# A change to a kernel

A Trainium2 kernel in raw Bass. Each change is traced through the code before it is run; then its result is given, and at the end why.

## The inputs

From the reference program:

~~~python
D_MODEL = 1024
BATCH = 1
SEQ = 256
DEPTH = 2
N_META = 16
N_HEADS = 16
N_KV_HEADS = 4
HEAD_DIM = 64
GROUP = N_HEADS // N_KV_HEADS
WINDOW = 128
BLOCK = 128
ATTN_SCALE = 1.0 / math.sqrt(HEAD_DIM)
Q_DIM = N_HEADS * HEAD_DIM
KV_DIM = N_KV_HEADS * HEAD_DIM
QKV_DIM = Q_DIM + 2 * KV_DIM
NEG_INF = -1e30
NUM_BUCKETS = 32
MAX_EXACT = NUM_BUCKETS // 2
MAX_DISTANCE = 128
RWKV_HEAD = 64
RWKV_HEADS = D_MODEL // RWKV_HEAD
D_DECAY_LORA = 64
D_AAA_LORA = 64
D_GATE_LORA = 160
GN_EPS = 64e-5
D_FF = int(round(8 * D_MODEL / 3 / 256)) * 256
N_EXPERTS = 8
TOP_K = 2
D_FF_EXPERT = 7 * D_MODEL // 2
ALPHA = (2 * DEPTH) ** 0.25
BETA = (8 * DEPTH) ** -0.25
LN_EPS = 1e-5
N_ATTN = (DEPTH + 1) // 2
N_RWKV = DEPTH // 2
kernel_name = "hybrid_swa_sink_rwkv7_moe_deepnorm"
~~~

The reference program's inputs, by name, type and shape:

~~~text
x: float32 [1, 256, 1024]
meta_tokens: float32 [16, 1024]
rel_bias: float32 [32, 16]
ln_mix_g: float32 [2, 1024]
ln_mix_b: float32 [2, 1024]
ln_ffn_g: float32 [2, 1024]
ln_ffn_b: float32 [2, 1024]
attn_w_qkv: float32 [1, 1024, 1536]
attn_b_qkv: float32 [1, 1536]
attn_sinks: float32 [1, 16]
attn_w_o: float32 [1, 1024, 1024]
rwkv_mu: float32 [1, 6, 1024]
rwkv_w0: float32 [1, 1024]
rwkv_w1: float32 [1, 1024, 64]
rwkv_w2: float32 [1, 64, 1024]
rwkv_a0: float32 [1, 1024]
rwkv_a1: float32 [1, 1024, 64]
rwkv_a2: float32 [1, 64, 1024]
rwkv_g1: float32 [1, 1024, 160]
rwkv_g2: float32 [1, 160, 1024]
rwkv_k_k: float32 [1, 1024]
rwkv_k_a: float32 [1, 1024]
rwkv_r_k: float32 [1, 16, 64]
rwkv_w_rkv: float32 [1, 3, 1024, 1024]
rwkv_lnx_g: float32 [1, 1024]
rwkv_lnx_b: float32 [1, 1024]
rwkv_w_o: float32 [1, 1024, 1024]
ffn_w_gu: float32 [1, 1024, 5632]
ffn_w_down: float32 [1, 2816, 1024]
moe_router: float32 [1, 1024, 8]
moe_w_gu: float32 [1, 8, 1024, 7168]
moe_w_down: float32 [1, 8, 3584, 1024]
~~~

## The kernel

This version passes the check below. Parts that the changes do not touch are left out, as marked.

~~~python
from contextlib import ExitStack
import numpy as np
import concourse.bass as bass
from concourse import mybir
from concourse.alu_op_type import AluOpType as ALU
F32, I32 = mybir.dt.float32, mybir.dt.int32
F32R = mybir.dt.float32r
ACT = mybir.ActivationFunctionType
AX = mybir.AxisListType
P = 128
D = 1024
KC = D // P
N_META, SEQ = 16, 256
T = N_META + SEQ
HEADS, KV_HEADS, HD = 16, 4, 64
WINDOW = 128
D_FF, D_FFE, EXPERTS = 2816, 3584, 8
FT, FTE = D_FF // P, D_FFE // P
ALPHA = 4 ** 0.25
LN_EPS, GN_EPS = 1e-5, 64e-5
DECAY = float(np.exp(-0.5))
# ... lines 22 to 28 stand in the diff
SL_O2 = SL_RKV + 12
# ... lines 30 to 38 stand in the diff
N_CH = -(-T // CH)
LEVELS = [2, 4, 8, 16, 32]
VECS = ["g0", "b0", "g1", "b1", "g2", "b2", "g3", "b3", "mu_r", "mu_k", "mu_v", "mu_w", "mu_a", "mu_g",
        "w0", "a0", "k_k", "k_a", "r_k", "lnx_g", "lnx_b", "b_q"]
VCOL = {n: KC * i for i, n in enumerate(VECS)}
VCOL["b_k"] = KC * len(VECS)
N_VEC = KC * len(VECS) + 2
def recurrence_order():
    def halves(names, c, i=0):
        return [(x, c, i, g) for x in names for g in range(2)]
    parts = {}
# ... lines 50 to 85 left out
GROUP = 512
GROUPS = D_FFE // GROUP
SL_GROUP = 4
CAP = 96
# ... lines 90 to 102 left out
MASKS = ["low2", "low2T", "upper_eq", "upper"] + [f"off{b}" for b in LEVELS] + ["eye64"]
def build(nc, A, OUT):
    ctx = ExitStack()
    with ctx:
        def sb(name, shape, dtype=F32):
            return ctx.enter_context(nc.sbuf_tensor(name, shape, dtype))
        def sem(name):
            return ctx.enter_context(nc.semaphore(name))
# ... lines 111 to 114 left out
        z_r, sq_r = sb("z_rounded", [P, KC, T], F32R), sb("sq_rounded", [P, KC, T], F32R)
        rstd = sb("rstd", [P, T])
        eye = sb("eye", [P, P])
# ... lines 118 to 120 left out
        vec = sb("vec", [P, N_VEC])
# ... lines 122 to 125 left out
        def rounded(name, start, shape):
            with ExitStack() as place:
                if start:
                    place.enter_context(nc.sbuf_tensor(f"before_{name}", [P, start], F32R))
                return place.enter_context(nc.sbuf_tensor(name, shape, F32R))
        PS = ctx.enter_context(nc.psum_tensor("PS", [P, 8, 512], F32))
        scratch = nc.dram_tensor("bias_lines", (HEADS, 2 * LINE), F32, kind="Internal").ap()
        def carve(start, *shape, memory=arena):
            n = int(np.prod(shape))
            assert start + n <= memory.shape[1], (start, shape)
# ... lines 136 to 142 stand in the diff
        from_head = carve(len(MASKS) * CH + KC * HEADS, KC, P, memory=spare)[0:HEADS]
        def columns_of(l):
            return slice(N_META if l == 3 else 0, T)
        def v_of(name, m):
# ... lines 147 to 158 stand in the diff
        onehot = carve(19046, 2 * LINE)
# ... lines 160 to 174 stand in the diff
        h_lo = rounded("h_lo", 2 * FT * T + KC * T, [P, KC, T])
        FREE = 2 * (FT + KC) * T
        sg = carve(FREE, T)
        gu = carve(FREE + T, T)
# ... lines 179 to 198 left out
        out_hi = rounded("out_hi", 2176, [P, KC, T])
        out_lo = rounded("out_lo", 4352, [P, KC, T])
# ... lines 201 to 220 left out
        w_hi = sb("w_hi", [P, 2, TILES * P], F32R)
        w_lo = sb("w_lo", [P, 2, TILES * P], F32R)
# ... lines 223 to 236 left out
        before = next_of(EXPERTS, EXPERTS)
# ... lines 238 to 251 left out
        hi_set, slab_taken = sem("slab_rounded"), sem("slab_split")
        hi_free, slab_used = sem("rounded_weights_used"), sem("slab_multiplied")
        h_hi_set, h_split = sem("h_rounded"), sem("h_split")
        dense_sig, dense_gate, gu_free = sem("dense_sigmoid"), sem("dense_gate"), sem("dense_hidden")
        dense_hi, dense_split = sem("dense_hidden_rounded"), sem("dense_hidden_split")
        mix_hi_set, mix_split = sem("mix_rounded"), sem("mix_split")
        out_hi_set, out_split = sem("rwkv_out_rounded"), sem("rwkv_out_split")
        gated = sem("expert_sigmoids")
        rows_set, gate_used = sem("hidden_rows_set"), sem("gate_times_sigmoid")
        hidT_ps, hid_hi_set, hid_split = sem("hidden_T_in_psum"), sem("rounded_hidden_set"), sem("hidden_split")
# ... lines 262 to 268 stand in the diff
        s_router = sem("router_loaded")
        s_line_ps = sem("bias_line_in_psum")
        s_line = sem("bias_line_kept")
        s_line_out = sem("bias_line_stored")
        s_bias = [sem(f"bias{t}_loaded") for t in range(len(Q_TILES))]
        s_ones = sem("ones_row_set")
        qkv_kept = sem("qkv_kept")
        sc_ps, sc_dve = sem("scores_in_psum"), sem("scores_dve_steps")
        sc_exp, sc_norm = sem("probs_exponentiated"), sem("probs_normalised")
        nrm = sem("norm_steps")
        pT_ps, pT_kept = sem("probs_T_in_psum"), sem("probs_T_kept")
        o_ps, o_kept, o_split = sem("attn_out_in_psum"), sem("attn_out_rounded"), sem("attn_out_split")
# ... lines 281 to 301 left out
        block = ctx.enter_context(nc.Block())
        @block.sync
        def _(sp):
            sp.dma_start(rbias[0:33, :], A["rel_bias"]).then_inc(s_attn, 16)
# ... lines 306 to 311 stand in the diff
                    sp.wait_ge(slab_taken, SLOTS * i + (j - SLOTS + 1))
                    sp.dma_start(ring[:, j:j + 1, :],
                                 A["slabs"][bass.ds(SLOTS * i + j, 1), :, :].rearrange("s p c -> p s c"))\
                      .then_inc(loaded[j], 16)
            for n in range(N_SLABS // SLOTS * SLOTS, N_SLABS):
                sp.wait_ge(slab_taken, n - SLOTS + 1)
                sp.dma_start(ring[:, n % SLOTS, :], A["slabs"][n, :, :]).then_inc(loaded[n % SLOTS], 16)
            sp.wait_ge(rt_dve, RT_FLAG)
            with sp.If(sp.value_load(flag[0:1, 0:1]) > 0):
                with sp.Fori(0, PASSES - 1) as i:
                    with sp.Fori(0, EXPERTS * SL_EXPERT // SLOTS) as c:
                        for j in range(SLOTS):
                            n = N_SLABS + j
                            sp.wait_ge(slab_taken, EXPERTS * SL_EXPERT * i + SLOTS * c + (n - SLOTS + 1))
                            sp.dma_start(ring[:, n % SLOTS:n % SLOTS + 1, :],
                                         A["slabs"][bass.ds(SLOTS * c + (SL_MOE + j), 1), :, :]
                                         .rearrange("s p c -> p s c")).then_inc(loaded[n % SLOTS], 16)
            sp.wait_ge(ln_act[3], LN_READY + 7)
            sp.dma_start(OUT, h[:, :, N_META:T]).then_inc(s_out, 16)
            sp.wait_ge(s_out, 16)
        @block.gpsimd
# ... lines 333 to 356 stand in the diff
            pool.dma_start(g2[:, :, :], A["lora2"][:, 1:3, :]).then_inc(s_lora2, 16)
            pool.wait_ge(slab_used, SL_MOE)
            pool.dma_start(router[:, :, :], A["router"]).then_inc(s_router, 16)
            pool.dma_start(before[:, :, :], A["before"]).then_inc(s_router, 16)
            pool.dma_start(places, A["places"][:, 0:PASSES * CAP + P]).then_inc(s_router, 16)
            pool.dma_start(ones[:, :], A["places"][:, PASSES * CAP + P:]).then_inc(s_router, 16)
        @block.tensor
        def _(pe):
            def products(n, b, width, pieces, tokens_stay=False, before=None):
                def mm(out, w, x, start, stop):
                    return pe.matmul(out, x, w, start=start, stop=stop) if tokens_stay else \
                        pe.matmul(out, w, x, start=start, stop=stop)
                pe.wait_ge(hi_set, n + 1)
                for i, (c, hi, lo, out, start, stop) in enumerate(pieces):
                    if before is not None:
                        before(i)
                    w = w_hi[:, b, width * c:width * (c + 1)]
                    mm(out, w, hi, start, False)
                    last = mm(out, w, lo, False, False)
                last.then_inc(hi_free, 1)
                pe.wait_ge(slab_taken, n + 1)
                for c, hi, lo, out, start, stop in pieces:
                    last = mm(out, w_lo[:, b, width * c:width * (c + 1)], hi, False, stop)
                last.then_inc(slab_used, 1)
            def linear(base, outs, chunks, x_hi, x_lo, ready, kept=None, before_out=0):
                for n in range(base, base + outs * chunks // TILES):
                    tiles = [divmod((n - base) * TILES + t, chunks) for t in range(TILES)]
                    def before(t):
                        m, k = tiles[t]
# ... lines 386 to 392 stand in the diff
                cols = columns_of(l)
                if l == 3:
                    pe.wait_ge(z_whole, 1)
                for k in range(KC):
# ... lines 397 to 406 left out
            pe.wait_ge(s_attn, 32)
            for i in range(3):
                n = min(512, 2 * LINE - 512 * i)
# ... lines 410 to 480 stand in the diff
                    def before(t):
                        if t == 0:
                            pe.wait_ge(gu_free, 2 * j + (f + 1))
                        if f == 0 and t < 8:
                            pe.wait_ge(h_split, KC + t + 1)
                    products(2 * j + (SL_GU + f), (SL_GU + f) % 2, P,
# ... lines 487 to 493 stand in the diff
                pe.wait_ge(mixed, k + 1)
                for c0, n, b in ((128, 128, 2), (256, 32, 3)):
                    mm = pe.matmul(PS[0:n, b, 0:T], lora1[:, k, c0:c0 + n], mix_g[:, k, :],
# ... lines 497 to 511 left out
            for i, (name, m) in enumerate(ITEMS):
                at = slice(P * m, P * (m + 1))
# ... lines 514 to 541 left out
            for i in range(3):
                for n in range(SL_RKV + 4 * i, SL_RKV + 4 * (i + 1)):
                    base = SL_RKV + 4 * i
                    def before(t):
                        m, k = divmod((n - base) * TILES + t, KC)
                        if k == 0:
                            if i == 0:
                                bank_free(len(ITEMS) + m)
                            elif i == 1:
                                pe.wait_ge(rkv_kept, m + 1)
                            elif m < 4:
                                pe.wait_ge(rkv_kept, 8 + m + 1)
                            elif m < 6:
                                pe.wait_ge(r_kept, m - 1)
                            else:
                                pe.wait_ge(pre_dve, PRE["kk1"])
                        if m == 0:
                            pe.wait_ge(mix_split, 8 * i + k + 1)
                    products(n, n % 2, P, [(t, mix_hi[i][:, k, :], mix_lo[i][:, k, :],
                                            PS[:, R_BANK[m] if i == 2 else m, 0:T], k == 0, k == KC - 1)
                                           for t in range(TILES) for m, k in [divmod((n - base) * TILES + t, KC)]],
                             before=before)
# ... lines 564 to 582 left out
            def per_head(g, b, n_out, width, *pairs, col=0):
                for m in range(4 * g, 4 * g + 4):
                    at = col + CH * (m - 4 * g)
# ... lines 586 to 611 left out
            order, _, DV = recurrence_order()
# ... lines 613 to 616 left out
            for part, c, *level in order:
                n, q = tokens_of(c), c % 2
                last = len(levels_of(c)) - 1
                if part == "first":
                    A, B, K, V = (by_feature(x, c) for x in (kk, a_, k_, v_))
# ... lines 622 to 673 left out
                elif part == "s":
                    for g in range(2):
                        per_head(g, 6, 64, CH, (by_token(bnat[q], c, CH), by_token(sam, c, CH)),
                                 (by_token(knat[q], c, CH), by_token(vnat[q], c, CH)))
# ... lines 678 to 684 stand in the diff
            def tokens_at(t):
                return slice(N_META + P * t, N_META + P * (t + 1))
            for t in range(TT):
# ... lines 688 to 734 left out
            def scatter(q, e, part):
                pe.wait_ge(yn_split, 2 * q + (part + 1))
# ... lines 737 to 743 left out
            def expert(o, q, e):
# ... lines 745 to 759 left out
                for i in range(SL_EXPERT):
                    g, part = i // SL_GROUP, i % SL_GROUP
                    at = slice(CAP * e, CAP * (e + 1))
# ... lines 763 to 804 left out
        def _(act):
            def round_slab(n):
                act.wait_ge(loaded[n % SLOTS], 16 * (n // SLOTS + 1))
                if n >= 2:
                    act.wait_ge(hi_free, n - 1)
                    act.wait_ge(slab_taken, n - 1)
                act.activation(w_hi[:, n % 2, :], ring[:, n % SLOTS, :], ACT.Copy).then_inc(hi_set, 1)
            def layer_norm(l):
# ... lines 813 to 818 left out
                for k in range(KC):
# ... lines 820 to 822 left out
                    if l == 0:
                        act.activation(h_hi[:, k, :], z[:, k, :], ACT.Identity, bias=v_of(f"b{l}", k))\
                           .then_inc(h_hi_set, 1)
            act.wait_ge(s_h0, 16)
            for k in range(KC):
# ... lines 828 to 875 stand in the diff
            def round_hidden(f):
                act.wait_ge(gu_free, f + 3)
                act.activation(dh_hi[:, f, :], dh[:, f % 2, :], ACT.Copy).then_inc(dense_hi, 1)
            for f in range(FT):
                round_slab(SL_GU + f + 2)
                act.wait_ge(slab_used, SL_GU + f + 1)
# ... lines 882 to 890 left out
            def round_mix(i, ks):
                for k in ks:
                    act.wait_ge(mixed, 24 + 8 * i + k + 1)
                    act.activation(mix_hi[i][:, k, :], mix[i][:, k, :], ACT.Copy).then_inc(mix_hi_set, 1)
# ... lines 895 to 899 left out
            act.activation(hidden[64:128, 0, :], PS[64:128, 4, 0:T], ACT.Copy).then_inc(l1_kept, 1)
            for i, (name, m) in enumerate(ITEMS):
# ... lines 902 to 904 left out
                out, bias = (cum, "w0") if name == "w" else (a_, "a0")
                act.activation(out[:, m, :], PS[:, i % 8, 0:T], ACT.Sigmoid, bias=v_of(bias, m)).then_inc(l2_kept, 1)
                if name == "a":
                    round_mix(0, [m])
            for j in range(12):
# ... lines 910 to 917 left out
                if j < 8:
                    act.wait_ge(slab_used, n + 1)
                    for m in (2 * j % 8, 2 * j % 8 + 1):
                        act.activation((v_, k_)[j // 4][:, m, :], PS[:, m, 0:T], ACT.Copy).then_inc(rkv_kept, 1)
                if j in (0, 1):
                    round_mix(1, range(4 * j, 4 * j + 4))
                if j == 4:
                    act.wait_ge(pre_dve, PRE["scan1"])
                    act.activation(e1[:, :, :], cum[:, :, :], ACT.Exp, scale=-DECAY).then_inc(pre_act, 1)
                if j in (5, 6):
                    round_mix(2, range(4 * (j - 5), 4 * (j - 5) + 4))
                if j == 5:
                    act.wait_ge(pre_act, PRE_A["e1"])
                    act.activation(em[:, :, :], cum[:, :, :], ACT.Exp, scale=DECAY).then_inc(pre_act, 1)
# ... lines 932 to 940 left out
            act.activation(rstd[0:HEADS, :], rstd[0:HEADS, :], ACT.Sqrt).then_inc(pre_act, 1)
# ... lines 942 to 947 left out
            act.activation(rstd[0:HEADS, :], rstd[0:HEADS, :], ACT.Sqrt).then_inc(gn_act, 1)
            round_slab(SL_O2 + 1)
            for k in range(KC):
                act.wait_ge(gn_dve, GN_OUT + 3 * (k + 1))
                act.activation(out_hi[:, k, :], r_[:, k, 0:T], ACT.Copy).then_inc(out_hi_set, 1)
# ... lines 953 to 972 left out
            def expert(o, q, e):
                for i in range(SL_EXPERT):
# ... lines 975 to 984 left out
                    if e == 0 and i == SL_PUT + 2:
                        act.wait_ge(put_ps, o + 1)
                        for c in range(2):
                            act.activation(put[0:CAP, 4 * c:4 * c + 4, :].rearrange("p (b e) t -> p b (e t)", b=2),
                                           PS[0:CAP, 4 + 2 * c:6 + 2 * c, :], ACT.Copy).then_inc(put_kept, 1)
                    if i % SL_GROUP == 3 and 1 <= i // SL_GROUP <= GROUPS:
                        g = i // SL_GROUP - 1
                        act.wait_ge(hidT_ps, GROUPS * q + (g + 1))
                        act.activation(hid_hi[:, 4 * g:4 * g + 4, :].rearrange("p k c -> p (k c)"),
                                       PS[:, 4 + g % 2, 0:4 * CAP], ACT.Copy).then_inc(hid_hi_set, 1)
            def round_out(q, e):
                act.wait_ge(slab_used, SL_EXPERT * q + (SL_MOE + SL_EXPERT))
                for i in range(2):
                    act.activation(yn_hi[0:CAP, GROUP * i:GROUP * (i + 1)], PS[0:CAP, 6 + i, :], ACT.Copy,
                                   scale=slot_gate[0:CAP, e:e + 1]).then_inc(yn_rounded, 1)
# ... lines 1000 to 1003 left out
            act.activation(ex[:, :, :], ex[:, :, :], ACT.Exp).then_inc(rt_act, 1)
# ... lines 1005 to 1022 left out
        def _(dve):
            class Steps:
                def __init__(self, s, n=0):
                    self.s, self.n = s, n
                def step(self, ins):
                    self.n = self.n + 1
                    ins.then_inc(self.s, 1)
                    dve.wait_ge(self.s, self.n)
                def mark(self, ins):
                    self.n = self.n + 1
                    ins.then_inc(self.s, 1)
            tt = lambda o, a, b, op=ALU.mult: dve.tensor_tensor(out=o, in0=a, in1=b, op=op)
            def split_slab(n):
                dve.wait_ge(hi_set, n + 1)
                if n >= 2:
                    dve.wait_ge(slab_used, n - 1)
                tt(w_lo[:, n % 2, :], ring[:, n % SLOTS, :], w_hi[:, n % 2, :].bitcast(F32), ALU.subtract)\
                    .then_inc(slab_taken, 1)
            def left(lo, x, hi, wait, value, done):
                dve.wait_ge(wait, value)
                tt(lo, x, hi.bitcast(F32), ALU.subtract).then_inc(done, 1)
            def residual(l, base, chunks):
                slabs = KC * chunks // TILES
                for n in range(slabs):
                    dve.wait_ge(slab_used, base + n + 1)
                    for m in range(KC):
                        if (chunks * (m + 1) - 1) // TILES == n:
                            dve.scalar_tensor_tensor(out=z[:, m, :], in0=h[:, m, :], scalar=ALPHA, in1=PS[:, m, 0:T],
                                                     op0=ALU.mult, op1=ALU.add).then_inc(zsum[l], 1)
                    if base + n + 2 < SL_MOE:
                        split_slab(base + n + 2)
            def layer_norm(l):
# ... lines 1055 to 1064 left out
                for k in range(KC):
                    s.mark(dve.scalar_tensor_tensor(out=z[:, k, cols], in0=z[:, k, cols], scalar=v_of(f"g{l}", k),
                                                    in1=rstd[:, cols], op0=ALU.mult, op1=ALU.mult))
            for i in range(3):
                n = min(512, 2 * LINE - 512 * i)
                dve.wait_ge(s_line_ps, i + 1)
# ... lines 1071 to 1118 stand in the diff
                dve.wait_ge(ln_act[0], LN_READY + k)
                left(h_lo[:, k, :], h[:, k, :], h_hi[:, k, :], h_hi_set, KC + k + 1, h_split)
            def split_hidden(f):
                left(dh_lo[:, f, :], dh[:, f % 2, :], dh_hi[:, f, :], dense_hi, f + 1, dense_split)
            for f in range(FT):
# ... lines 1124 to 1140 left out
            def mixture(out, name, k):
                dve.scalar_tensor_tensor(out=out[:, k, :], in0=z[:, k, :], scalar=v_of(name, k),
                                         in1=h[:, k, :], op0=ALU.mult, op1=ALU.add).then_inc(mixed, 1)
# ... lines 1144 to 1180 left out
            for j in range(12):
# ... lines 1182 to 1221 left out
                if j == 9:
# ... lines 1223 to 1228 left out
                    parts = kk[:, 6:8, :].rearrange("p m (i t) -> p (m i) t", i=2)
# ... lines 1230 to 1245 left out
            def step(ins):
                ins.then_inc(c_dve, 1)
                steps.append(ins)
# ... lines 1249 to 1254 left out
            for part, c, *level in order:
# ... lines 1256 to 1269 left out
                if part == "first":
                    at = MASKS.index("upper_eq")
# ... lines 1272 to 1311 left out
                elif part == "y":
                    both("y", r_[:, :, CH * c:CH * c + n], 4)
                    for g in range(2):
                        at = (slice(None), slice(4 * g, 4 * g + 4), slice(CH * c, CH * c + n))
# ... lines 1316 to 1381 left out
            def build_picks(first):
                four = [P, TT, EXPERTS // 2, CAP]
                for half in range(2):
                    at = slice(4 * half, 4 * half + 4)
# ... lines 1386 to 1410 left out
            def keep_slot_gates(o):
                dve.wait_ge(slots_ps, o + 1)
                at = 2 * EXPERTS + 1
# ... lines 1414 to 1417 left out
            def split_out(q, e):
                for i in range(2):
                    at = slice(GROUP * i, GROUP * (i + 1))
                    dve.wait_ge(yn_rounded, 2 * q + (i + 1))
                    dve.scalar_tensor_tensor(out=yn_lo[0:CAP, at], in0=PS[0:CAP, 6 + i, :], scalar=slot_gate[0:CAP, e:e + 1],
                                             in1=yn_hi[0:CAP, at].bitcast(F32), op0=ALU.mult, op1=ALU.subtract)\
                       .then_inc(yn_split, 1)
            def add_out(q, part):
                dve.wait_ge(scattered, 2 * q + (part + 1))
                for i in range(2):
                    m = 4 * part + 2 * i
                    at = z[:, m:m + 2, N_META:T]
# ... lines 1430 to 1455 left out
            dve.tensor_scalar(z[:, :, N_META:T], h[:, :, N_META:T], ALPHA, None, ALU.mult).then_inc(zsum[3], 1)
# ... lines 1457 to 1476 left out
def slabs_of(tiles):
    n = tiles.shape[0] // TILES
    return tiles.reshape(n, TILES, P, P).transpose(0, 2, 1, 3).reshape(n, P, TILES * P)
def tiles_of(w):
    k, m = w.shape
    return w.reshape(k // P, P, m // P, P).transpose(2, 0, 1, 3).reshape(-1, P, P)
# ... lines 1483 to 1493 left out
def constants():
# ... lines 1495 to 1502 left out
    eye = np.eye(P, dtype=np.float32)
    same = (i[:, None] // 64 == i[None, :] // 64).astype(np.float32)
    squares = np.concatenate([eye, np.full((P, P), 1.0 / D, np.float32), same, same / 64], 1).astype(np.float32)
# ... lines 1506 to 1511 left out
    before = np.broadcast_to((np.arange(8)[None, :] < np.arange(8)[:, None]).astype(np.float32), (P, 8, 8))
# ... lines 1513 to 1525 left out
def layout(x, meta_tokens, rel_bias, ln_mix_g, ln_mix_b, ln_ffn_g, ln_ffn_b, attn_w_qkv, attn_b_qkv, attn_sinks,
           attn_w_o, rwkv_mu, rwkv_w0, rwkv_w1, rwkv_w2, rwkv_a0, rwkv_a1, rwkv_a2, rwkv_g1, rwkv_g2, rwkv_k_k,
           rwkv_k_a, rwkv_r_k, rwkv_w_rkv, rwkv_lnx_g, rwkv_lnx_b, rwkv_w_o, ffn_w_gu, ffn_w_down, moe_router,
           moe_w_gu, moe_w_down):
    order = head_order()
    feats = np.concatenate([np.arange(64 * q, 64 * q + 64) for q in order])
# ... lines 1532 to 1538 stand in the diff
        down = moe_w_down[0, e].reshape(FTE // 2, 2, P, D).transpose(0, 2, 1, 3).reshape(FTE // 2, P, 2 * D)
        gate_up = moe_w_gu[0, e].reshape(2, KC // 2, P, 2, GROUPS, GROUP).transpose(4, 3, 0, 2, 1, 5)
        parts += [gate_up.reshape(GROUPS * SL_GROUP, P, TILES * P), down]
    vecs = [ln_mix_g[0], ln_mix_b[0], ln_ffn_g[0], ln_ffn_b[0], ln_mix_g[1], ln_mix_b[1], ln_ffn_g[1], ln_ffn_b[1],
# ... lines 1543 to 1560 left out
def kernel(**inputs):
# ... lines 1562 to 1566 left out
    A = {n[3:]: nc.dram_tensor(n, a.shape, F32, kind="ExternalInput").ap() for n, a in arrays.items()}
# ... lines 1568 to 1571 left out
~~~

## The check

Each version is built for the chip and then run in the instruction-level simulator with its race detector on. The run must end, and the outputs must be finite and agree with the reference within bounds. A version can fail by a data race, a semaphore race, a deadlock, NaN or inf, wrong values, a read of memory that it has not written, or a refusal by the build. The simulator fills memory that was never written with NaN and refuses most reads of bytes that still belong to an earlier tile.

## Change 1, to the kernel above

~~~diff
--- before.py
+++ after.py
@@ -22,7 +22,7 @@
 NEG = -1e30
 TILES = 16
 SLOTS = 7
-SL_QK, SL_V, SL_WO = 0, 5, 6
+SL_K, SL_V, SL_Q, SL_WO = 0, 1, 2, 6
 SL_GU = SL_WO + 4
 SL_DN = SL_GU + FT
 SL_RKV = SL_DN + FT * KC // TILES
@@ -30,9 +30,15 @@
 SL_MOE = SL_O2 + 4
 SL_EXPERT = FTE + FTE * KC // TILES
 N_SLABS = SL_MOE + EXPERTS * SL_EXPERT
-Q_TILES = [(0, 96, 96), (96, 96, 192), (192, 80, 272)]
-KN_AT = [0, 96, 288]
-KN_ALL = 560
+Q_TILES = [(0, 96, 96), (96, 96, 192), (192, 80, 224)]
+KEYS = [[(0, 0, N_META), (1, N_META, 96)], [(0, 0, N_META), (1, N_META, 192)], [(0, 0, N_META), (1, 64, T)]]
+KN_AT = [0, 97, 290]
+KN_ALL = 515
+KN_MAX = 225
+V_TILES = [[(0, 96)], [(0, 128), (1, 64)], [(2, 128), (3, 96)]]
+V_ROWS = [(2, 0, 0, 0, 16), (2, 16, 0, 64, 64), (2, 80, 1, 0, 48), (3, 0, 1, 48, 80), (3, 80, 4, 0, 16)]
+UNITS = [(r // 2, 2 * s + r % 2) for s in range(4) for r in range(6)]
+KEPT_K, KEPT_V = 4, 7
 Q_MAX = 96
 LINE = 2 * T - 1
 CH = 64
@@ -136,7 +142,7 @@
             v = memory[:, start:start + n]
             if len(shape) == 1:
                 return v
-            names = "abcd"[:len(shape)]
+            names = "abcde"[:len(shape)]
             return v.rearrange(f"p ({' '.join(names)}) -> p {' '.join(names)}", **dict(zip(names, shape)))
         masks = carve(0, len(MASKS), CH, memory=spare)
         to_head = carve(len(MASKS) * CH, KC, HEADS, memory=spare)
@@ -147,12 +153,15 @@
             return vec[:, VCOL[name] + m:VCOL[name] + m + 1]
         def v_all(name, n=T):
             return vec[:, VCOL[name]:VCOL[name] + KC].unsqueeze(2).broadcast_to([P, KC, n])
-        qk = carve(0, 10, T)
-        vn = carve(2720, 3, 256)
-        bias = carve(3488, HEADS * KN_ALL)
-        sb_ = carve(12448, 2, 2, T + 1)
-        pr = carve(13540, 2, 2, T + 1)
-        prT = carve(14632, 2, 2, 3, 96)
+        qx = carve(0, KC, T)
+        kx = carve(2176, 2, T + 1)
+        kx_last = carve(2722, 2, KN_MAX)
+        vn = carve(3172, 4, 256)
+        v_tail = carve(17704, 256)
+        bias = carve(4196, HEADS * KN_ALL)
+        sb_ = carve(12436, 2, 2, KN_MAX)
+        pr = carve(13336, 2, 2, KN_MAX)
+        prT = carve(14236, 2, 2, 2, 2, 96)
         o_hi = rounded("o_hi", 15784, [P, KC, T])
         o_lo = rounded("o_lo", 15784 + KC * T, [P, KC, T])
         line = carve(17960, 2 * LINE)
@@ -160,15 +169,14 @@
         rbias = carve(20132, HEADS)
         bv = carve(20148, 256)
         sinks = carve(20404, HEADS)
-        mx = carve(20420, 2)
-        negm = carve(20422, 2, 2)
+        mn = carve(20422, 2, 2)
         den = carve(20426, 2, 2)
         rden = carve(20430, 2)
         ones_row = carve(20432, P)
         def bias_of(t):
-            qn, kn = Q_TILES[t][1:]
+            n = Q_TILES[t][2] + 1
             s = HEADS * KN_AT[t]
-            return bias[:, s:s + HEADS * kn].rearrange("p (h k) -> p h k", h=HEADS)
+            return bias[:, s:s + HEADS * n].rearrange("p (h k) -> p h k", h=HEADS)
         dh_hi = rounded("dh_hi", 0, [P, FT, T])
         dh_lo = rounded("dh_lo", FT * T, [P, FT, T])
         h_hi = rounded("h_hi", 2 * FT * T, [P, KC, T])
@@ -262,7 +270,8 @@
         hn_ps, hn_hi_set, hn_split = sem("tokens_T_in_psum"), sem("tokens_T_rounded"), sem("tokens_T_split")
         x_hi_ps, x_lo_ps = sem("gathered_hi_in_psum"), sem("gathered_lo_in_psum")
         x_hi_kept, x_lo_kept = sem("gathered_hi_kept"), sem("gathered_lo_kept")
-        s_const = sem("consts_loaded")
+        s_early, s_const = sem("vectors_and_eye_loaded"), sem("consts_loaded")
+        s_sink_cols, s_vrows = sem("sink_columns_set"), sem("value_rows_moved")
         s_attn = sem("attn_consts_loaded")
         s_h0, s_bv, s_sinks = sem("h0_loaded"), sem("value_bias_loaded"), sem("sinks_loaded")
         s_lora1, s_lora2 = sem("lora_in_loaded"), sem("lora_out_loaded")
@@ -306,6 +315,9 @@
             sp.dma_start(onehot[0:33, :], A["onehot"]).then_inc(s_attn, 16)
             sp.dma_start(h[:, :, :], A["h0"]).then_inc(s_h0, 16)
             for j in range(SLOTS):
+                if j == SL_WO:
+                    for s in s_bias:
+                        sp.wait_ge(s, 32)
                 sp.dma_start(ring[:, j, :], A["slabs"][j, :, :]).then_inc(loaded[j], 16)
             with sp.Fori(1, N_SLABS // SLOTS) as i:
                 for j in range(SLOTS):
@@ -333,24 +345,31 @@
         def _(pool):
             pool.dma_start(bv[0:1, :], A["b_v"]).then_inc(s_bv, 16)
             pool.dma_start(sinks[:, :], A["sinks"].broadcast_to([P, HEADS])).then_inc(s_sinks, 16)
-            pool.dma_start(vec[:, :], A["vecs"]).then_inc(s_const, 16)
-            pool.dma_start(eye[:, :], A["squares"][:, 0:P]).then_inc(s_const, 16)
+            pool.dma_start(vec[:, :], A["vecs"]).then_inc(s_early, 16)
+            pool.dma_start(eye[:, :], A["squares"][:, 0:P]).then_inc(s_early, 16)
+            pool.memset(kx[:, :, 0:1], 0.0).then_inc(s_ones, 1)
+            pool.memset(ones_row[0:1, :], 1.0).then_inc(s_ones, 1)
+            pool.wait_ge(s_line, 3)
+            pool.dma_start(scratch, line[0:HEADS, :])\
+                .then_inc(s_line_out, 16)
+            pool.wait_ge(s_line_out, 16)
+            for t, (q0, qn, kn) in enumerate(Q_TILES):
+                at = 1
+                for s, k0, k1 in KEYS[t]:
+                    src = bass.AP(tensor=scratch.tensor, offset=s * LINE + T - q0 - qn + k0,
+                                  ap=[[1, qn], [2 * LINE, HEADS], [1, k1 - k0]])
+                    pool.dma_start(bias_of(t)[0:qn, :, at:at + k1 - k0], src).then_inc(s_bias[t], 16)
+                    at = at + k1 - k0
+            pool.wait_ge(qkv_kept, KEPT_V)
+            for tile, row, source, first, n in V_ROWS:
+                rows = v_tail if source == 4 else vn[:, source, :]
+                pool.dma_start(vn[row:row + n, tile, :], rows[first:first + n, :]).then_inc(s_vrows, 16)
             pool.dma_start(ones_d[:, :], A["squares"][:, P:2 * P]).then_inc(s_const, 16)
             pool.dma_start(same_head[:, :], A["squares"][:, 2 * P:3 * P]).then_inc(s_const, 16)
             pool.dma_start(mean_head[:, :], A["squares"][:, 3 * P:4 * P]).then_inc(s_const, 16)
             pool.dma_start(masks[:, :, :], A["masks"]).then_inc(s_const, 16)
             pool.dma_start(to_head[:, :, :], A["to_head"]).then_inc(s_const, 16)
             pool.dma_start(from_head[:, :, :], A["from_head"]).then_inc(s_const, 16)
-            pool.memset(ones_row[0:1, :], 1.0).then_inc(s_ones, 1)
-            pool.wait_ge(s_line, 3)
-            pool.dma_start(scratch, line[0:HEADS, :])\
-                .then_inc(s_line_out, 16)
-            pool.wait_ge(s_line_out, 16)
-            for t, (q0, qn, kn) in enumerate(Q_TILES):
-                for s, k0, k1 in ((0, 0, N_META), (1, N_META, kn)):
-                    src = bass.AP(tensor=scratch.tensor, offset=s * LINE + T - q0 - qn + k0,
-                                  ap=[[1, qn], [2 * LINE, HEADS], [1, k1 - k0]])
-                    pool.dma_start(bias_of(t)[0:qn, :, k0:k1], src).then_inc(s_bias[t], 16)
             pool.wait_ge(slab_used, SL_DN + 2)
             pool.dma_start(lora1[:, :, :], A["lora1"]).then_inc(s_lora1, 16)
             pool.dma_start(w2a2, A["lora2"][:, 0, :]).then_inc(s_lora2, 16)
@@ -386,7 +405,7 @@
                         if k == 0 and kept is not None and m + before_out >= 8:
                             pe.wait_ge(kept, m + before_out - 7)
                         if m == 0:
-                            pe.wait_ge(ready[0], ready[1] + k)
+                            pe.wait_ge(ready[0], ready[1](k))
                     products(n, n % 2, P, [(t, x_hi(k), x_lo(k), PS[:, m, 0:T], k == 0, k == chunks - 1)
                                            for t, (m, k) in enumerate(tiles)], before=before)
             def layer_norm(l):
@@ -410,71 +429,92 @@
                 pe.matmul(PS[0:HEADS, i, 0:n], rbias[0:33, :], onehot[0:33, 512 * i:512 * i + n],
                           start=True, stop=True).then_inc(s_line_ps, 1)
             pe.wait_ge(s_line, 3)
-            for n in range(SL_QK, SL_V):
-                def before(t):
-                    m, k = 2 * n + t // 8, t % 8
-                    if k == 0 and m >= 8:
-                        pe.wait_ge(qkv_kept, m - 7)
-                    if m == 0:
-                        pe.wait_ge(h_split, k + 1)
-                products(n, n % 2, P, [(t, sq_r[:, t % 8, :], z_r[:, t % 8, :], PS[:, (2 * n + t // 8) % 8, 0:T],
-                                        t % 8 == 0, t % 8 == 7) for t in range(TILES)], before=before)
-            pe.wait_ge(s_ones, 1)
+            def before(t):
+                if t < KC:
+                    pe.wait_ge(h_split, t + 1)
+            products(SL_K, SL_K % 2, P, [(t, sq_r[:, t % 8, :], z_r[:, t % 8, :], PS[:, t // 8, 0:T],
+                                          t % 8 == 0, t % 8 == 7) for t in range(TILES)], before=before)
+            pe.wait_ge(s_ones, 2)
             pe.wait_ge(s_bv, 16)
-            pe.wait_ge(qkv_kept, 5)
             tokens = [(t, min(P, T - P * t)) for t in range(3)]
             for t, n in tokens:
                 pe.matmul(PS[0:n, 2 + t, 0:256], ones_row[0:1, 0:n], bv[0:1, :], start=True, stop=False)
             products(SL_V, SL_V % 2, 256,
                      [(k, sq_r[:, k, P * t:P * t + n], z_r[:, k, P * t:P * t + n], PS[0:n, 2 + t, 0:256],
                        False, k == KC - 1) for t, n in tokens for k in range(KC)], tokens_stay=True)
-            pe.wait_ge(qkv_kept, 13)
-            pe.wait_ge(s_const, 128)
-            units = [(t, m) for t in range(3) for m in range(8)]
+            def queries(s, part):
+                n = SL_Q + s
+                w = lambda lo, t: (w_lo if lo else w_hi)[:, n % 2, P * t:P * (t + 1)]
+                out = lambda t: PS[:, 6 + t // 8, 0:T]
+                if part == 0:
+                    pe.wait_ge(hi_set, n + 1)
+                    if s:
+                        pe.wait_ge(qkv_kept, KEPT_V + 2 * s)
+                for t in range(6 * part, min(6 * part + 6, TILES)):
+                    pe.matmul(out(t), w(False, t), sq_r[:, t % 8, :], start=t % 8 == 0, stop=False)
+                    mm = pe.matmul(out(t), w(False, t), z_r[:, t % 8, :], start=False, stop=False)
+                if part == 2:
+                    mm.then_inc(hi_free, 1)
+                    pe.wait_ge(slab_taken, n + 1)
+                for t in ((), (), range(4), range(4, TILES))[part]:
+                    mm = pe.matmul(out(t), w(True, t), sq_r[:, t % 8, :], start=False, stop=t % 8 == 7)
+                if part == 3:
+                    mm.then_inc(slab_used, 1)
             def scores(u):
-                t, m = units[u]
+                t, m = UNITS[u]
                 q0, qn, kn = Q_TILES[t]
-                if u >= 2:
-                    pe.wait_ge(sc_dve, 4 * (u - 1))
+                pe.wait_ge(qkv_kept, KEPT_V + 2 * (m // 2 + 1))
+                if u:
+                    pe.wait_ge(sc_dve, 2 * u - 1)
                 for p in range(2):
                     o = slice(64 * p, 64 * p + 64)
-                    mm = pe.matmul(PS[0:qn, 2 * (u % 2) + p, 0:kn], qk[o, m, T - q0 - qn:T - q0],
-                                   qk[o, 8 + m // 4, 0:kn], start=True, stop=True)
+                    mm = pe.matmul(PS[0:qn, p, 0:kn + 1], qx[o, m, T - q0 - qn:T - q0],
+                                   (kx_last if t == 2 else kx)[o, m // 4, 0:kn + 1], start=True, stop=True)
                 mm.then_inc(sc_ps, 1)
-            def parts(u):
-                kn = Q_TILES[units[u][0]][2]
-                return [(i, min(P, kn - P * i)) for i in range(-(-kn // P))]
-            def probs_times_values(u):
-                t, m = units[u]
-                qn = Q_TILES[t][1]
-                pe.wait_ge(pT_kept, u + 1)
+            def transposes(u):
+                t, m = UNITS[u]
+                qn, parts = Q_TILES[t][1], V_TILES[t]
+                pe.wait_ge(sc_norm, u + 1)
                 if u >= 2:
-                    pe.wait_ge(o_split, u - 1)
+                    pe.wait_ge(pT_kept, u - 1)
                 for p in range(2):
-                    g = 2 * (m // 4) + p
-                    for i, n in parts(u):
-                        mm = pe.matmul(PS[64 * p:64 * p + 64, 6 + u % 2, 0:qn], vn[0:n, i, 64 * g:64 * g + 64],
-                                       prT[0:n, u % 2, p, i, 0:qn], start=i == 0, stop=i == len(parts(u)) - 1)
+                    for i, (_, n) in enumerate(parts):
+                        at = qn * (len(parts) * p + i)
+                        mm = pe.transpose(PS[0:n, 2 + u % 2, at:at + qn], pr[0:qn, u % 2, p, 1 + P * i:1 + P * i + n],
+                                          eye[0:qn, 0:qn])
+                mm.then_inc(pT_ps, 1)
+            def probs_times_values(w):
+                t, m = UNITS[2 * w]
+                qn, parts = Q_TILES[t][1], V_TILES[t]
+                pe.wait_ge(pT_kept, 2 * w + 2)
+                if w >= 2:
+                    pe.wait_ge(o_split, w - 1)
+                if w == 2:
+                    pe.wait_ge(s_vrows, 16 * len(V_ROWS))
+                for i, (tile, n) in enumerate(parts):
+                    for p in range(2):
+                        g = 2 * (m // 4) + p
+                        out = PS[64 * p:64 * p + 64, 4 + w % 2, 0:2 * qn].rearrange("p (m q) -> p m q", m=2)
+                        mm = pe.matmul(out, vn[0:n, tile, 64 * g:64 * g + 64], prT[0:n, w % 2, p, i, :, 0:qn],
+                                       start=i == 0, stop=i == len(parts) - 1)
                 mm.then_inc(o_ps, 1)
+            for part in range(4):
+                queries(0, part)
+            pe.wait_ge(s_early, 32)
             scores(0)
             scores(1)
-            for u, (t, m) in enumerate(units):
-                qn = Q_TILES[t][1]
-                if u + 2 < len(units):
+            for u in range(len(UNITS)):
+                s, r = divmod(u, 6)
+                if u + 2 < len(UNITS):
                     scores(u + 2)
-                pe.wait_ge(sc_norm, u + 1)
-                if u:
-                    pe.wait_ge(pT_kept, u)
-                for p in range(2):
-                    for i, n in parts(u):
-                        mm = pe.transpose(PS[0:n, 4 + p, 96 * i:96 * i + qn], pr[0:qn, u % 2, p, P * i:P * i + n],
-                                          eye[0:qn, 0:qn])
-                mm.then_inc(pT_ps, 1)
-                if u:
-                    probs_times_values(u - 1)
-            probs_times_values(len(units) - 1)
-            pe.wait_ge(o_split, len(units))
-            linear(SL_WO, 8, KC, lambda k: o_hi[:, k, :], lambda k: o_lo[:, k, :], (o_split, 1))
+                if s < 3 and r < 4:
+                    queries(s + 1, r)
+                transposes(u)
+                if u and u % 2 == 0:
+                    probs_times_values(u // 2 - 1)
+            probs_times_values(len(UNITS) // 2 - 1)
+            linear(SL_WO, 8, KC, lambda k: o_hi[:, k, :], lambda k: o_lo[:, k, :], (o_split, lambda k: 3 * (k // 2) + 3))
+            pe.wait_ge(s_const, 96)
             layer_norm(0)
             with pe.Fori(0, FT // 2) as j:
                 for f in range(2):
@@ -487,7 +527,7 @@
                              [(t, h_hi[:, t % 8, :], h_lo[:, t % 8, :], PS[:, 2 * f + t // 8, 0:T], t % 8 == 0, t % 8 == 7)
                               for t in range(TILES)], before=before)
             pe.wait_ge(gu_free, FT + 2)
-            linear(SL_DN, 8, FT, lambda k: dh_hi[:, k, :], lambda k: dh_lo[:, k, :], (dense_split, 1))
+            linear(SL_DN, 8, FT, lambda k: dh_hi[:, k, :], lambda k: dh_lo[:, k, :], (dense_split, lambda k: k + 1))
             layer_norm(1)
             pe.wait_ge(s_lora1, 16)
             for k in range(KC):
@@ -678,7 +718,7 @@
             head_sums(mean_head[:, :], lambda m: r_[:, m, :], c_dve, len(DV), gn_pe)
             head_rows(gn_act, 1, gn_pe)
             rows_to_features(gn_dve, 3, gn_pe)
-            linear(SL_O2, 8, KC, lambda k: out_hi[:, k, :], lambda k: out_lo[:, k, :], (out_split, 1))
+            linear(SL_O2, 8, KC, lambda k: out_hi[:, k, :], lambda k: out_lo[:, k, :], (out_split, lambda k: k + 1))
             layer_norm(2)
             pe.wait_ge(ln_act[2], LN_READY + 7)
             pe.wait_ge(s_router, 64)
@@ -828,48 +868,59 @@
                 act.activation(sq_r[:, k, :], h[:, k, :], ACT.Copy).then_inc(h_hi_set, 1)
             round_slab(0)
             round_slab(1)
-            act.wait_ge(s_const, 128)
-            for m in range(10):
-                if m % 2 == 0:
-                    round_slab(m // 2 + 2)
-                act.wait_ge(slab_used, m // 2 + 1)
-                b = v_of("b_q", m) if m < 8 else v_of("b_k", m - 8)
-                act.activation(qk[:, m, ::-1] if m < 8 else qk[:, m, :], PS[:, m % 8, 0:T], ACT.Identity, bias=b)\
-                    .then_inc(qkv_kept, 1)
-            round_slab(SL_V + 2)
+            act.wait_ge(s_early, 32)
+            round_slab(SL_Q)
+            act.wait_ge(slab_used, SL_K + 1)
+            for j in range(2):
+                act.activation(kx[:, j, 1:T + 1], PS[:, j, 0:T], ACT.Identity, bias=v_of("b_k", j)).then_inc(qkv_kept, 1)
+            act.wait_ge(qkv_kept, 2)
+            act.wait_ge(s_ones, 2)
+            act.activation(kx_last[:, :, 0:17], kx[:, :, 0:17], ACT.Copy).then_inc(qkv_kept, 1)
+            act.activation(kx_last[:, :, 17:KN_MAX], kx[:, :, 65:T + 1], ACT.Copy).then_inc(qkv_kept, 1)
+            round_slab(SL_Q + 1)
             act.wait_ge(slab_used, SL_V + 1)
             for t in range(3):
                 n = min(P, T - P * t)
-                act.activation(vn[0:n, t, :], PS[0:n, 2 + t, 0:256], ACT.Copy).then_inc(qkv_kept, 1)
-            units = [(t, m) for t in range(3) for m in range(8)]
+                act.activation(vn[0:n, t, :] if t < 2 else v_tail[0:n, :], PS[0:n, 2 + t, 0:256], ACT.Copy)\
+                    .then_inc(qkv_kept, 1)
+            def keep_queries(s):
+                act.wait_ge(slab_used, SL_Q + s + 1)
+                for m in (2 * s, 2 * s + 1):
+                    act.activation(qx[:, m, ::-1], PS[:, 6 + m % 2, 0:T], ACT.Identity, bias=v_of("b_q", m))\
+                       .then_inc(qkv_kept, 1)
             def exps(u):
-                q0, qn, kn = Q_TILES[units[u][0]]
-                act.wait_ge(sc_dve, 4 * (u + 1))
+                q0, qn, kn = Q_TILES[UNITS[u][0]]
+                act.wait_ge(sc_dve, 2 * (u + 1))
                 for p in range(2):
-                    a = act.activation(pr[0:qn, u % 2, p, 0:kn + 1], sb_[0:qn, u % 2, p, 0:kn + 1], ACT.Exp,
-                                       bias=negm[0:qn, u % 2, p:p + 1], accum_out=den[0:qn, u % 2, p:p + 1])
+                    a = act.activation(pr[0:qn, u % 2, p, 0:kn + 1], sb_[0:qn, u % 2, p, 0:kn + 1], ACT.Exp, scale=-1.0,
+                                       bias=mn[0:qn, u % 2, p:p + 1], accum_out=den[0:qn, u % 2, p:p + 1])
                 a.then_inc(sc_exp, 1)
-            def keep_out(u):
-                t, m = units[u]
+            def keep_out(w):
+                t, m = UNITS[2 * w]
                 q0, qn, kn = Q_TILES[t]
-                act.wait_ge(o_ps, u + 1)
-                act.activation(o_hi[:, m, q0:q0 + qn], PS[:, 6 + u % 2, 0:qn], ACT.Copy).then_inc(o_kept, 1)
+                act.wait_ge(o_ps, w + 1)
+                act.activation(o_hi[:, m:m + 2, q0:q0 + qn],
+                               PS[:, 4 + w % 2, 0:2 * qn].rearrange("p (m q) -> p m q", m=2), ACT.Copy).then_inc(o_kept, 1)
+            keep_queries(0)
             exps(0)
-            for u, (t, m) in enumerate(units):
-                q0, qn, kn = Q_TILES[t]
-                if u + 1 < len(units):
+            for u, (t, m) in enumerate(UNITS):
+                s, r = divmod(u, 6)
+                qn, parts = Q_TILES[t][1], V_TILES[t]
+                if u + 1 < len(UNITS):
                     exps(u + 1)
+                if u >= 3 and u % 2:
+                    keep_out((u - 3) // 2)
                 act.wait_ge(pT_ps, u + 1)
-                full, part = kn // P, kn % P
-                src = PS[:, 4:6, 0:288].rearrange("p b (i q) -> p b i q", i=3)
-                if full:
-                    a = act.activation(prT[:, u % 2, :, 0:full, 0:qn], src[:, :, 0:full, qn - 1::-1], ACT.Copy)
-                if part:
-                    a = act.activation(prT[0:part, u % 2, :, full, 0:qn], src[0:part, :, full, qn - 1::-1], ACT.Copy)
+                src = PS[:, 2 + u % 2, 0:2 * len(parts) * qn].rearrange("p (b i q) -> p b i q", b=2, i=len(parts))
+                for i, (_, n) in enumerate(parts):
+                    a = act.activation(prT[0:n, u // 2 % 2, :, i, m % 2, 0:qn], src[0:n, :, i, ::-1], ACT.Copy)
                 a.then_inc(pT_kept, 1)
-                if u >= 1:
-                    keep_out(u - 1)
-            keep_out(len(units) - 1)
+                if s < 3 and r == 3:
+                    keep_queries(s + 1)
+                if r == 4:
+                    round_slab(SL_Q + 2 + s)
+            keep_out(len(UNITS) // 2 - 2)
+            keep_out(len(UNITS) // 2 - 1)
             for n in range(SL_WO, SL_GU):
                 round_slab(n + 2)
             layer_norm(0)
@@ -1071,48 +1122,51 @@
                 dve.tensor_copy(line[0:HEADS, 512 * i:512 * i + n], PS[0:HEADS, i, 0:n]).then_inc(s_line, 1)
             for k in range(KC):
                 left(z_r[:, k, :], h[:, k, :], sq_r[:, k, :], h_hi_set, k + 1, h_split)
-            for n in range(SL_WO + 2):
+            for n in range(SL_Q + 2):
                 split_slab(n)
-            units = [(t, m) for t in range(3) for m in range(8)]
             sc, nr = Steps(sc_dve), Steps(nrm)
             def biased(u):
-                t, m = units[u]
+                t, m = UNITS[u]
                 q0, qn, kn = Q_TILES[t]
                 if m == 0:
                     dve.wait_ge(s_bias[t], 32)
                 dve.wait_ge(sc_ps, u + 1)
                 if u >= 2:
                     dve.wait_ge(sc_exp, u - 1)
-                sc.mark(dve.scalar_tensor_tensor(
-                    out=sb_[0:qn, u % 2, :, 0:kn], in0=PS[0:qn, 2 * (u % 2):2 * (u % 2) + 2, 0:kn],
-                    scalar=HD ** -0.5, in1=bias_of(t)[0:qn, 2 * m:2 * m + 2, :], op0=ALU.mult, op1=ALU.add))
-                sc.step(dve.tensor_copy(sb_[0:qn, u % 2, :, kn:kn + 1],
-                                        sinks[0:qn, 2 * m:2 * m + 2].unsqueeze(2)))
-                sc.step(dve.tensor_reduce(out=mx[0:qn, :], in_=sb_[0:qn, u % 2, :, 0:kn + 1], axis=AX.X, op=ALU.max))
-                sc.mark(dve.tensor_scalar(negm[0:qn, u % 2, :], mx[0:qn, :], -1.0, None, ALU.mult))
-            def split_out(u):
-                t, m = units[u]
+                sc.step(dve.scalar_tensor_tensor(
+                    out=sb_[0:qn, u % 2, :, 0:kn + 1],
+                    in0=PS[0:qn, 0:2, 0:kn + 1], scalar=-HD ** -0.5, in1=bias_of(t)[0:qn, 2 * m:2 * m + 2, :], op0=ALU.mult, op1=ALU.subtract))
+                sc.mark(dve.tensor_reduce(out=mn[0:qn, u % 2, :], in_=sb_[0:qn, u % 2, :, 0:kn + 1], axis=AX.X, op=ALU.min))
+            def split_out(w):
+                t, m = UNITS[2 * w]
                 q0, qn, kn = Q_TILES[t]
-                left(o_lo[:, m, q0:q0 + qn], PS[:, 6 + u % 2, 0:qn], o_hi[:, m, q0:q0 + qn], o_kept, u + 1, o_split)
+                left(o_lo[:, m:m + 2, q0:q0 + qn], PS[:, 4 + w % 2, 0:2 * qn].rearrange("p (m q) -> p m q", m=2),
+                     o_hi[:, m:m + 2, q0:q0 + qn], o_kept, w + 1, o_split)
             dve.wait_ge(s_sinks, 16)
+            for t, (q0, qn, kn) in enumerate(Q_TILES):
+                dve.tensor_copy(bias_of(t)[0:qn, :, 0:1], sinks[0:qn, :].unsqueeze(2)).then_inc(s_sink_cols, 1)
+            dve.wait_ge(s_sink_cols, 3)
             biased(0)
             biased(1)
-            for u, (t, m) in enumerate(units):
+            for u, (t, m) in enumerate(UNITS):
+                s, r = divmod(u, 6)
                 q0, qn, kn = Q_TILES[t]
                 dve.wait_ge(sc_exp, u + 1)
                 if u:
                     dve.wait_ge(sc_norm, u)
                 nr.step(dve.reciprocal(rden[0:qn, :], den[0:qn, u % 2, :]))
                 for p in range(2):
-                    i = dve.tensor_scalar(pr[0:qn, u % 2, p, 0:kn], pr[0:qn, u % 2, p, 0:kn],
+                    i = dve.tensor_scalar(pr[0:qn, u % 2, p, 1:kn + 1], pr[0:qn, u % 2, p, 1:kn + 1],
                                           rden[0:qn, p:p + 1], None, ALU.mult)
                 i.then_inc(sc_norm, 1)
-                if u + 2 < len(units):
+                if u + 2 < len(UNITS):
                     biased(u + 2)
-                if u >= 2:
-                    split_out(u - 2)
-            split_out(len(units) - 2)
-            split_out(len(units) - 1)
+                if u >= 4 and u % 2 == 0:
+                    split_out(u // 2 - 2)
+                if r == 4:
+                    split_slab(SL_Q + 2 + s)
+            split_out(len(UNITS) // 2 - 2)
+            split_out(len(UNITS) // 2 - 1)
             residual(0, SL_WO, KC)
             layer_norm(0)
             for k in range(KC):
@@ -1532,7 +1586,7 @@
     wqkv, bqkv = attn_w_qkv[0], attn_b_qkv[0]
     wq, wk, wv = wqkv[:, :D][:, feats], wqkv[:, D:D + 256], wqkv[:, D + 256:]
     v_slab = wv.reshape(KC, P, 256).transpose(1, 0, 2).reshape(1, P, KC * 256)
-    parts = [slabs_of(tiles_of(np.concatenate([wq, wk], 1))), v_slab, slabs_of(tiles_of(attn_w_o[0][feats])),
+    parts = [slabs_of(tiles_of(wk)), v_slab, slabs_of(tiles_of(wq)), slabs_of(tiles_of(attn_w_o[0][feats])),
              slabs_of(gate_up_tiles(ffn_w_gu[0])), slabs_of(tiles_of(ffn_w_down[0]))]
     parts += [slabs_of(tiles_of(rwkv_w_rkv[0, i])) for i in (2, 1, 0)] + [slabs_of(tiles_of(rwkv_w_o[0]))]
     for e in range(EXPERTS):
~~~

### Trace

1. Hunks in order.
 - Slabs are renumbered: K 0, V 1, Q 2..5, WO 6.
 - `Q_TILES`, `KEYS`, `KN_AT`, `V_TILES`, `V_ROWS`, `UNITS` and `KEPT_*` change or are new.
 - `carve` takes five names.
 - The attention buffers are moved: `qx`, `kx`, `kx_last`, `vn`, `v_tail`, `bias`, `sb_`, `pr`, `prT`, `mn`.
 - New semaphores: `s_early`, `s_sink_cols`, `s_vrows`.
 - SP waits for `s_bias` before slab 6.
 - Pool is reordered, memsets `kx` column 0 and moves value rows.
 - PE: K, V, split `queries`, one score buffer (banks 0,1), transposes in banks 2,3, paired outputs in banks 4,5, queries in banks 6,7.
 - ACT: `kx`, `kx_last`, `keep_queries`, negated exponent, paired `keep_out`.
 - DVE: sink columns, min instead of max, paired `split_out`.
 - Host slab order changes.

2. Arena extents, in words: `qx` 0..2176, `kx` ..2722, `kx_last` ..3172, `vn` ..4196, `bias` 4196+16·515=12436, `sb_` ..13336, `pr` ..14236, `prT` +1536=15772, below `o_hi` at 15784. `v_tail` 17704..17960 lies inside chunk 7 of `o_hi` (17688..17960). Is it overwritten too early? Chunk 7 is first written by `keep_out(9)`, after `o_ps` 10. PE waits `pe.wait_ge(s_vrows, 16 * len(V_ROWS))` at w=2, so the DMA has read `v_tail` by then. `o_lo` covers `line`, which Pool has finished reading before `s_bias`, on which `biased(0)` waits.

3. Keys and rows. Tile 2 uses keys 0..15 and 64..271, 224 in all. `kx_last` has 17+208=225 columns. `V_ROWS` gives tile 2 16+64+48=128 rows and tile 3 80+16=96 rows, matching `[(2, 128), (3, 96)]`. The bias DMAs start at column 1, two per tile, so 32 per semaphore. Column 0 comes from `sinks`, under `dve.wait_ge(s_sink_cols, 3)`. With `kx` column 0 zero, that score becomes −sink. Then exp(−sb+mn) is the usual softmax, since mn is minus the maximum. The arithmetic is right.

4. `qkv_kept`: two for `kx`, two for `kx_last` (4), three for V (7), then two per query slab. `scores` waits 7+2(m//2+1), which is 9 for m=0,1 and 15 for m=6,7. `queries(s)` for s≥1 waits 7+2s, so banks 6,7 have been read. The copies to `kx_last` wait `qkv_kept` 2 and `s_ones` 2, and the two memsets supply that 2.

5. Query parts: hi products 0–5, 6–11, 12–15; then lo 0–3 and 4–15. `hi_free` increments on t=15 in part 2, `slab_used` on the last lo. Each bank's group opens with `start=t % 8 == 0` only once, so no second `first_mm` clears its bits. Slabs rounded on ACT: 0,1,2,3, then 4..7 at r==4, then 8..11. DVE splits the same sequence. No slab is skipped.

6. Scores and transposes. `scores(u)` waits `sc_dve` 2u−1, the end of the subtraction of unit u−1, so single banks 0,1 are free. `transposes(u)` waits `pT_kept` u−1; the width is at most 2·2·96=384 of 512 columns. `pr` and `den` slots are rewritten by `exps(u+1)` after ACT has seen `pT_ps` u, which follows `sc_norm` u. `prT` slot 0 is rewritten at u=4, after `keep_out(0)` at u=3 has seen `o_ps` 1. A middle trip, u=4: `scores(6)` needs `qkv_kept` 11 from `keep_queries(1)` at ACT's u=3, which needs `slab_used` 4 from PE's u=3. No cycle shows there.

7. Paired outputs, counted on three engines; `UNITS` has 24 entries, so w runs 0..11.
 - PE: `if u and u % 2 == 0: probs_times_values(u // 2 - 1)` gives w=0 at u=2 up to w=10 at u=22, then 11 after the loop. Twelve increments of `o_ps`.
 - DVE: `if u >= 4 and u % 2 == 0: split_out(u // 2 - 2)` gives 0..9 (u=22 gives 9), then 10 and 11. Twelve.
 - ACT: `if u >= 3 and u % 2: keep_out((u - 3) // 2)` gives 0 at u=3, 1 at u=5, and at u=23, 20//2=10. After the loop `keep_out(len(UNITS) // 2 - 2)` is 10 again, then 11.

 Does the loop really reach 10? u=23 is the last trip, odd and at least 3, so it does. ACT runs thirteen calls, with w=10 twice.

8. Consequence for w=10. The first call makes `o_kept` 11, and `split_out(10)` waits 11: `left(..., o_kept, w + 1, o_split)`. DVE then reads bank 4 and `o_hi[:, 6:8, 192:272]`. The second `keep_out(10)` waits only `o_ps` 11, long met, and writes that same `o_hi` while reading bank 4. Does anything order it against the DVE read? ACT's remaining waits in between are `pT_ps` 24, which follows `sc_norm` 24; but DVE issues `split_out(10)` after that increment. No ACT wait names `o_split`. The write and the read are unordered, and two engines touch one bank × quadrant, which the Trainium skill's PSUM page describes as a collision even for read against read.

9. Consequence for w=11. Here m=6 again: `UNITS[22]` is (2, 6), s=3, r=4. Correction: `UNITS[20]` (w=10) is r=2, tile 1, so the region in step 8 is columns 96:192; the conflict is unchanged. For w=11 `split_out(11)` waits `o_kept` 12, and the duplicate supplies the twelfth increment. `keep_out(11)` gives the thirteenth. DVE may therefore read `o_hi[:, 6:8, 192:272]` before ACT writes it, and bank 5 while PE's `probs_times_values(11)` is writing it. PE starts that only after `pT_kept` 24, just ahead of the duplicate on ACT, so real overlap is likely.

10. Remaining places. `linear(SL_WO)` waits `o_split` 3(k//2)+3, up to 12, matching the three tiles per pair of chunks. `s_early` 32 and `s_const` 96 match two and six DMAs; whether an unseen line waits for the old 128 is left out. SP's wait for `s_bias` depends only on `s_attn`, `s_line` and Pool's earlier work, so it ends. The host order of slabs agrees with the new constants.

11. Weighing. The layout, softmax and slab counts hold. The extra `keep_out(10)` is present on every run: it conflicts with `split_out(10)`, and its increment releases `split_out(11)` early. Stale values or NaN in the last tile of chunks 6 and 7 would follow, but the unordered accesses are met first. The forecast is a data race on `o_hi` and PSUM banks 4 and 5.

Verdict before the run: it fails with a data race (chance of passing: 4 in 100).

### Result

The version read memory that it had not written, or went out of bounds.

~~~text
RuntimeError: Attempt to read data for sbuf tensor o_hi (id: 23) accessed memory that's potentially conflicting with
  - arena (line 130, 
~~~

## Trying a fix

Step 9 found it: the surplus `o_kept` lets `split_out(11)` read `o_hi[:, 6:8, 192:272]` too early. Chunk 7's words 17880 to 17960 still belong to `v_tail` in `arena`, as the cut message names. The repair needs one `keep_out(10)`; dropping the later keeps the loop's pattern.

~~~diff
--- before.py
+++ after.py
@@ -920,5 +920,4 @@
                 if r == 4:
                     round_slab(SL_Q + 2 + s)
-            keep_out(len(UNITS) // 2 - 2)
             keep_out(len(UNITS) // 2 - 1)
             for n in range(SL_WO, SL_GU):
~~~

ACT now makes twelve `keep_out` calls: 0 to 10 in the loop and 11 after it. The twelfth `o_kept` therefore follows the write that `split_out(11)` reads, and nothing rewrites w=10 under DVE. `keep_out(10)` at u=23 waits for `o_ps` 11, which PE gives at u=22, so no deadlock is added. The remaining risk is a second fault that the first hid, perhaps in a left-out wait on `s_const`. Chance of passing: 88 in 100.

The patched version passed the check.

The run confirms that dropping the second `keep_out(10)` cures the fault; the patched version was not run on a chip. It gives up no part of the change and adds no wait. Ending the loop's calls before u=23 and keeping both calls after the loop would also give twelve. One reading goes too far: the message names `o_hi` and `arena`; `v_tail` and the word numbers come from the code.

## Why change 1 failed

The check refuses most reads of bytes that still belong to an earlier tile, and a wait for a count cannot tell which call supplied the increment. Before the change, `keep_out(u - 1)` and one call after the loop kept each unit once.

A chip could give wrong results too (not run): `o_lo` could be formed from old bytes, and DVE could read bank 5 during PE's write, a collision by the Trainium skill's PSUM page.

The trace in hindsight. Steps 7 and 9 reached the cause. Step 11 went wrong in ranking: "the unordered accesses are met first" was asserted without comparing the two events.

In step 8 the two accesses are unordered, yet need not overlap. `split_out(10)` becomes ready once DVE passes u=23 and `o_kept` is 11, while the duplicate must still follow `pT_ps` 24 and the ACT copies. Whether the race detector would have reported that pair, the run does not show, since it stopped at the read. In step 9 the duplicate itself releases DVE, while `keep_out(11)` waits for the last product on PE, so the early read is the likely order.

Step 2 had noted that `v_tail` lies in chunk 7 of `o_hi`, but asked only about overwriting. Joined to step 9, it points to a refused read rather than to the stale values or NaN of step 11.

The unordered rewrite of step 8 is absent from the patched version, because that call is gone.

To carry over. When a loop's drain is rewritten, count every call and increment, trip by trip, against the consumer's waits. If a surplus increment releases a read early, look up which tensor last wrote those bytes before choosing how the check will fail.
